# A change to a kernel

A Trainium2 kernel in Tile. Each change is traced through the code before it is run; then its result is given, and at the end why.

## The inputs

From the reference program:

~~~python
D_MODEL = 1024
BATCH = 1
SEQ = 256
DEPTH = 1
N_MEM = 256
EPS = 1e-6
NEG = -1e30
A_HEADS = 16
A_HEAD_DIM = 64
A_WIDTH = A_HEADS * A_HEAD_DIM
MOBA_BLOCK = 256
MOBA_TOPK = 3
MOBA_Q_CHUNK = 32
ROPE_THETA = 10000.0
B_HEADS = 8
B_KEY_DIM = 128
B_VAL_DIM = D_MODEL // B_HEADS
B_KEY_WIDTH = B_HEADS * B_KEY_DIM
B_VAL_WIDTH = B_HEADS * B_VAL_DIM
HGRN_CHUNK = 64
X_HEADS = 4
X_HEAD_DIM = D_MODEL // X_HEADS
FFN_HIDDEN = ((8 * D_MODEL + 3 * 256 - 1) // (3 * 256)) * 256
IN_WIDTHS = (A_WIDTH, A_WIDTH, A_WIDTH, B_KEY_WIDTH, B_KEY_WIDTH, B_VAL_WIDTH, B_VAL_WIDTH, D_MODEL, D_MODEL)
IN_WIDTH = A_WIDTH * 3 + B_KEY_WIDTH * 2 + B_VAL_WIDTH * 2 + D_MODEL * 2
DEPTH_2 = 2
N_MIXERS = 4
HEAD_DIM = 64
Q_BLOCK = 128
D_FF = 2816
NEG_2 = -1e30
FORCE = 1e9
NSA_HQ = 16
NSA_HKV = 4
CMP_BLOCK = 32
CMP_STRIDE = 16
CMP_HIDDEN = 256
SEL_BLOCK = 64
SEL_TOPK = 16
NSA_WINDOW = 512
NSA_IN = NSA_HQ * HEAD_DIM + 6 * NSA_HKV * HEAD_DIM + 3 * NSA_HQ
DIFF_H = 8
GDN_H = 8
def setup_inputs(seed=0):
    out = dict(first_inputs(seed))
    for name, value in second_inputs(seed + 1).items():
        if name != "x":
            out[name + "_2"] = value
    return out
def setup_inputs(seed=0):
    import zlib
    import numpy as np
    out = dict(_drawn_inputs(seed))
    spreads = {}
    factors = {'norm_mix_g': 3.833,
     'hgrn_norm_g': 5.602,
     'norm_x_g': 8.0,
     'norm_mem_g': 8.0,
     'norm_ffn_g': 2.885,
     'ffn1_norm_2': 4.095,
     'mix_norm_2': 2.791,
     'ffn2_norm_2': 5.061,
     'nsa_q_norm_2': 8.0,
     'nsa_k_norm_2': 8.0,
     'nsa_cmp_pos_2': 7.91,
     'diff_q_norm_2': 5.183,
     'diff_k_norm_2': 6.27,
     'diff_subln_2': 6.478}
    for name, (base, spread) in spreads.items():
        noise = np.random.default_rng([zlib.crc32(name.encode()), seed]).standard_normal(out[name].shape)
        drawn = base * np.exp(spread * noise) if base else spread * noise
        out[name] = __import__('jax').numpy.asarray(drawn.astype(out[name].dtype))
    for name, factor in factors.items():
        out[name] = (out[name] * factor).astype(out[name].dtype)
    return out
~~~

## The kernel

This version passes the check below. Parts that the changes do not touch are left out, as marked.

~~~python
# ... lines 1 to 6 stand in the diff
from concourse import mybir
from concourse._compat import with_exitstack
F32 = mybir.dt.float32
F32R = mybir.dt.float32r
I32 = mybir.dt.int32
I8 = mybir.dt.int8
# ... lines 13 to 15 left out
P = 128
S = 256
D = 1024
EPS = 1e-6
BIG = 3.0e38
LAM_INIT = 0.8 - 0.6 * math.exp(-0.3)
HG_LEVELS = (64, 32, 16, 8, 4, 2, 1)
def shape_constants():
# ... lines 24 to 39 left out
    for tt, st in ((0, 0), (1, 0), (1, 1)):
        d = (tt * P + rows) - (st * P + np.arange(P)[None, :])
        blocks.append(np.where(d >= 0, d.astype(np.float64), 1e30))
    ndist = -np.concatenate(blocks, 1).astype(np.float32)
# ... lines 44 to 47 left out
    for tt in range(2):
# ... lines 49 to 56 left out
    ident = np.eye(P, dtype=np.float32)
    small = np.concatenate([freq, np.broadcast_to(np.concatenate([inv16, inv8, slope]), (P, 48))], 1).astype(np.float32)
    return {"c_ident": ident, "c_small": np.ascontiguousarray(small), "c_dist": np.ascontiguousarray(ndist),
            "c_cmp": np.ascontiguousarray(cmpb), "c_seg": np.ascontiguousarray(hg), "c_sel": np.ascontiguousarray(sel)}
def split_terms(value, bits, n):
    out = []
    for k in range(n):
# ... lines 64 to 68 left out
        out.append(c)
        value -= c
    return out
@with_exitstack
def tile_kernel(ctx: ExitStack, tc: tile.TileContext, A, out):
    nc = tc.nc
# ... lines 75 to 87 stand in the diff
        return ctx.enter_context(tc.tile_pool(name=name, bufs=bufs, **kw))
    cpool = pool("consts")
    rawp = pool("raw")
    splitp = pool("split")
    bigp = pool("big")
# ... lines 93 to 100 left out
    def big(shape, dt=F32, s="big"):
        return bigp.tile(shape, dt, name=nm(s), tag="B", bufs=NBIG)
    class Feat:
        def __init__(self, s, dt=F32):
            self.s, self.dt, self.t = s, dt, {}
        def tile(self, i):
            if i not in self.t:
                self.t[i] = big([P, 4, S], self.dt, self.s)
# ... lines 109 to 111 left out
        def pair(self, c):
            return self.tile(c // 4)[:, c % 4:c % 4 + 2, :].rearrange("p c t -> p (c t)")
    class Tok:
        def __init__(self, s, dt=F32):
            self.s, self.dt, self.t = s, dt, {}
        def tile(self, i):
            if i not in self.t:
                self.t[i] = big([P, 2, 512], self.dt, self.s)
            return self.t[i]
        def __call__(self, tt, a, n):
# ... lines 122 to 129 stand in the diff
    def tn(shape, s, bufs=4, dt=F32):
        return tiny.tile(shape, dt, name=nm(s), tag=s, bufs=bufs)
    def bank(s="at"):
        tag = "S" if s in BS else "T"
        return psat.tile([P, 512], F32, name=nm(s), tag=tag, bufs=2)
# ... lines 135 to 138 left out
    xsrc = A["x"][0].rearrange("(t p) d -> p t d", p=P)
    ident = cpool.tile([P, P], F32, name="ident")
# ... lines 141 to 143 left out
    nc.scalar.dma_start(ident, A["c_ident"])
    nc.scalar.dma_start(gr0, A["norm_mix_g"][0].rearrange("(c p) -> c p", p=P))
# ... lines 146 to 153 left out
    GC = {"norm_mix_g": 192}
    def gc(name, k=0):
        c = GC[name] + k
        return gcol[:, c:c + 1]
# ... lines 158 to 179 left out
    def transpose_gains():
        tp = bank("gt")
# ... lines 182 to 187 left out
        V.tensor_scalar(yi, ms.bitcast(I32), 1, None, op0=ALU.logical_shift_right)
        V.tensor_scalar(yi, yi, -1.0, float(0x5F3759DF), op0=ALU.mult, op1=ALU.add)
        y = yi.bitcast(F32)
        for _ in range(3):
# ... lines 192 to 197 left out
    def sumsq_half(src, tt, n, ss, pin=lambda ins: ins):
        j = wk([P, 512], "sq", 2)
        pin(SC.activation(j, src(tt, n * 512, 512), AF.Square, accum_out=ss[:, 2 * tt + n:2 * tt + n + 1]))
    def finish_rstd(ss, k=None):
        ms = tn([P, 2], "ms", 4)
        V.tensor_reduce(ms, ss.rearrange("p (t n) -> p t n", n=2), AX.X, ALU.add)
        V.tensor_scalar(ms, ms, 1.0 / D, EPS, op0=ALU.mult, op1=ALU.add)
        r = rsqrt(ms, 2)
        k = tn([P, 2], "rstd", 8) if k is None else k
        V.tensor_copy(k, r)
        return k
    pending = []
    hold = [0]
    def defer(fn, age=1):
        pending.append([age, fn])
    def tick():
# ... lines 214 to 220 stand in the diff
    def now(fn, age=0):
        fn(lambda ins: ins)
    def transposed_pair(src, c0, hi, lo, g, when=now, age=2):
        def f(pin):
            tp = bank("xt")
            for cc in range(2):
                for tt in range(2):
                    pin(T.transpose(tp[:, cc * 256 + tt * P:cc * 256 + (tt + 1) * P],
                                    src(tt, (c0 + cc) * P, P), ident))
            if g is None:
                split_evac(tp, hi.pair(c0), lo.pair(c0))
            else:
                for cc in range(2):
                    c = c0 + cc
                    src_ps = tp[:, cc * 256:(cc + 1) * 256]
                    SC.activation(hi(c), src_ps, AF.Copy, scale=g(c))
                    V.scalar_tensor_tensor(lo(c), src_ps, g(c), f32(hi(c)), op0=ALU.mult, op1=ALU.subtract)
        when(f, age)
# ... lines 239 to 241 left out
    def split_evac(ps, hi, lo):
        SC.activation(hi, ps, AF.Copy)
        V.tensor_tensor(lo, ps, f32(hi), ALU.subtract)
# ... lines 245 to 267 left out
    def proj(xT, w, nchunks, evac, lead=False, rows=None, pre=None, final=False):
        hi, lo = xT
        kc = w.shape[0] // P
        rows = rows or rows_of(w)
        units = [(k, min(4, kc - k)) for k in range(0, kc, 4)]
        def products(o, c, tt, h, l):
# ... lines 274 to 280 stand in the diff
            T.matmul(o, b, h, start=False, stop=(c == kc - 1))
        groups = [[n] for n in range(len(nchunks))]
        if lead and len(nchunks) > 1:
            groups = [[0, 1]] + groups[2:]
        for grp in groups:
# ... lines 286 to 289 left out
            for k0, nk in units:
                for n in grp:
                    early = (pre or {}).pop((k0, n), None)
# ... lines 293 to 310 left out
                    if k0 + nk == kc:
                        for tt in range(2):
                            for c, h, l in parts:
                                products(ps[n, tt][:, :wd], c, tt, h, l)
                            evac(n, tt, ps[n, tt])
                    yield
    def unit(g):
        while next(g, None) == "part":
            pass
    def run(*gens):
        for g in gens:
            for _ in g:
                pass
    def weave(main, fill, rate=None, at=()):
        acc = 0.0
        for i, _ in enumerate(main):
            acc += at.count(i + 1) if rate is None else rate
            while acc >= 1.0:
                unit(fill)
# ... lines 330 to 341 stand in the diff
        res = {}
        ss = tn([P, 4], "ss", 4)
        def evac(n, tt, ps):
            xs = x[:, tt, n * 512:(n + 1) * 512]
            V.scalar_tensor_tensor(xs, ps, alpha, xs, op0=ALU.mult, op1=ALU.add)
            if g is None:
                nc.sync.dma_start(out[0, tt * P:(tt + 1) * P, n * 512:(n + 1) * 512], xs)
                return
            if tt == 1:
                if "x" not in res:
                    res["x"] = new_xT(s)
                transposed_half(xa, n, res["x"][0], res["x"][1], g, defer)
                if n == 1:
                    res["r"] = tn([P, 2], "rstd", 8)
                def f(pin):
                    for t2 in range(2):
                        sumsq_half(xa, t2, n, ss)
                    if n == 1:
                        finish_rstd(ss, res["r"])
                defer(f)
        return proj(xT, w, cols(0, D), evac, lead, rows, final=g is None), res
# ... lines 363 to 365 left out
    def ffn(xT, rs, w_in, w_out, alpha, g, s):
# ... lines 367 to 370 left out
        def evac(n, tt, ps):
            s_ = wk([P, 256], "silu", 2)
            SC.activation(s_, ps[:, 0:256], AF.Silu, scale=rs[:, tt:tt + 1])
            h = wk([P, 256], "hid", 6)
            V.scalar_tensor_tensor(h, ps[:, 256:512], rs[:, tt:tt + 1], s_, op0=ALU.mult, op1=ALU.mult)
            hs[n, tt] = h
            if tt == 1:
                def f(pin):
                    tp = bank("ht")
                    for cc in range(2):
                        for t2 in range(2):
                            pin(T.transpose(tp[:, cc * 256 + t2 * P:cc * 256 + (t2 + 1) * P],
                                            hs[n, t2][:, cc * P:(cc + 1) * P], ident))
                    split_evac(tp, hh.pair(2 * n), hl.pair(2 * n))
                defer(f)
        run(proj((xT[0], xT[1]), w_in,
                 [[(n * 256, 256), (nF + n * 256, 256)] for n in range(nF // 256)], evac, lead=True))
        return finish(residual((hh, hl), w_out, alpha, g, s, lead=False))
    def to_T(src, blocks, dst, scale=None, age=2):
        def part(b):
            def f(pin):
                tp = bank("tT")
# ... lines 393 to 399 left out
    def segment_norm(ps2, rs, nseg, extra=None):
        w = nseg * 64
        ss = tn([P, 2, nseg], "sseg", 3)
        for tt in range(2):
            sq = wk([P, 512], "sq", 2)
            SC.activation(sq[:, :w], ps2[tt], AF.Square, scale=rs[:, tt:tt + 1])
            V.tensor_reduce(ss[:, tt, :], sq[:, :w].rearrange("p (s w) -> p s w", w=64), AX.X, ALU.add)
        sf = ss.rearrange("p t s -> p (t s)")
        V.tensor_scalar(sf, sf, 1.0 / 64, EPS, op0=ALU.mult, op1=ALU.add)
        r = rsqrt(sf, 2 * nseg).rearrange("p (t s) -> p t s", t=2)
        for tt in range(2):
            if extra is None:
                V.tensor_scalar(r[:, tt, :], r[:, tt, :], rs[:, tt:tt + 1], None, op0=ALU.mult)
            else:
                V.scalar_tensor_tensor(r[:, tt, :], r[:, tt, :], rs[:, tt:tt + 1], extra, op0=ALU.mult, op1=ALU.mult)
        return r
# ... lines 416 to 450 stand in the diff
    def evac_copy(dst, src):
        flip[0] ^= 1
        if flip[0]:
            SC.activation(dst, src, AF.Copy)
        else:
# ... lines 456 to 468 stand in the diff
    nc.sync.dma_start(x[:, :, 512:1024], xsrc[:, :, 512:1024])
    xT1 = xT1h, xT1l = new_xT("x1")
    g1 = lambda c: gc("norm_mix_g", c)
    tp = bank("gt")
    T.transpose(tp[:, 0:8], gr0, ident[:8, :8])
    V.tensor_copy(gcol[:, 192:200], tp[:, 0:8])
    transposed_half(xa, 0, xT1h, xT1l, g1)
    evac_1 = []
    qkv = proj(xT1, w_in, [[(c, 512)] for c in (2048, 2560, 0, 1024, 512, 1536)], lambda *a: evac_1[0](*a), lead=True,
               pre=pre)
    unit(qkv)
    transposed_half(xa, 1, xT1h, xT1l, g1)
    unit(qkv)
    ss1 = tn([P, 4], "ss", 4)
    for n in range(2):
        for tt in range(2):
# ... lines 485 to 489 left out
    for tt in range(2):
# ... lines 491 to 495 left out
        V.tensor_scalar(kk, kk, MAGIC, MAGIC, op0=ALU.add, op1=ALU.subtract)
# ... lines 497 to 502 left out
    SC.activation(cs, ang, AF.Sin, scale=0.5)
# ... lines 504 to 506 left out
    for tt in range(2):
# ... lines 508 to 510 left out
    qTa, kTa, va = Feat("qTa"), Feat("kTa"), Tok("va")
    roped = {}
    def evac_qkv(n, tt, ps):
# ... lines 514 to 516 left out
        kind, half = n % 2, n // 2 - 1
# ... lines 518 to 527 left out
        if tt == 1:
            dst = (qTa, kTa)[kind]
            c0 = 4 * half
# ... lines 531 to 533 left out
    ndist = cpool.tile([P, 384], F32, name="ndist")
# ... lines 535 to 548 left out
    for _ in range(4):
        unit(qkv)
    causal = cpool.tile([P, 384], F32, name="causal")
# ... lines 552 to 554 left out
    SC.activation(lbl[0], lbl[0], AF.Tanh, scale=0.5)
    V.tensor_scalar(lc, lbl[0], -0.25, 0.25, op0=ALU.mult, op1=ALU.add)
    late(SC.activation(seg, st0, AF.Copy))
    late(SC.activation(seg1, st1, AF.Copy))
    late(V.tensor_copy(sel, st2))
    for _ in range(2):
        unit(qkv)
    transpose_gains()
    gx = cpool.tile([P, 16], F32, name="gx")
    for i in range(3):
        V.tensor_tensor(gx[:, i:i + 1], gc("nsa_q"), gc("nsa_k", i), ALU.mult)
    V.tensor_tensor(gx[:, 3:4], gc("diff_q"), gc("diff_k"), ALU.mult)
    V.tensor_scalar(gx[:, 4:5], gc("diff_subln_2"), 1.0 - LAM_INIT, None, op0=ALU.mult)
    V.tensor_tensor(gx[:, 8:16], gcol[:, GC["final_norm_g"]:GC["final_norm_g"] + 8],
                    gcol[:, GC["ffn1_norm_2"]:GC["ffn1_norm_2"] + 8], ALU.mult)
    flush()
    oTah, oTal = new_xT("oa")
    def attn_a():
# ... lines 573 to 595 stand in the diff
    for a in amats:
        G.memset(a, 0.0)
    ssb = tn([P, 2, 8], "ssb", 1)
    yTh, yTl = new_xT("yb")
    ga = Tok("ga")
    def silu_tanh(ps, tt, dst):
        th = wk([P, 512], "th", 2)
        SC.activation(th, ps, AF.Tanh, scale=rsh[:, tt:tt + 1])
        z = wk([P, 512], "zz", 2)
        SC.activation(z, ps, AF.Copy, scale=rs1[:, tt:tt + 1])
        V.scalar_tensor_tensor(dst, th, 1.0, z, op0=ALU.add, op1=ALU.mult)
    def evac_gate(g):
        def f(n, tt, ps):
            SC.activation(g(tt, n * 512, 512), ps, AF.Tanh, scale=rsh[:, tt:tt + 1])
# ... lines 610 to 612 left out
        V.scalar_tensor_tensor(g, g, 1.0, ps, op0=ALU.add, op1=ALU.mult)
    class Hgrn:
# ... lines 615 to 651 left out
        def evac_q(self, _, tt, ps):
# ... lines 653 to 655 left out
            if tt == 1:
                to_T(lambda i, t2: self.tok["q", t2][:, i * P:(i + 1) * P], 4,
                     lambda b: self.qT[:, b:b + 2, :].rearrange("p c t -> p (c t)"),
                     scale=0.5 * 128 ** -0.5)
# ... lines 660 to 663 left out
        def head(self, hh_):
            hd = 4 * self.n + hh_
            cs_ = slice(hh_ * P, (hh_ + 1) * P)
            qT, kT = self.qT[:, hh_, :], self.kT[:, hh_, :]
# ... lines 668 to 712 left out
            for tt in range(2):
                j = wk([P, P], "ax", 2)
                SC.activation(j, o[:, tt * P:(tt + 1) * P], AF.Square, accum_out=ssb[:, tt, hd:hd + 1])
            V.tensor_tensor(self.og[:, :, cs_], o[:, 0:2 * P].rearrange("p (t c) -> p t c", t=2), self.og[:, :, cs_],
                            ALU.mult)
            yield
        def finish(self):
            n = self.n
            ms = tn([P, 2, 4], "msd", 2)
            V.tensor_scalar(ms, ssb[:, :, 4 * n:4 * n + 4], 1.0 / P, EPS, op0=ALU.mult, op1=ALU.add)
            rb = rsqrt(ms.rearrange("p t h -> p (t h)"), 8)
            V.tensor_scalar(rb, rb, 0.5, None, op0=ALU.mult)
            for tt in range(2):
                yv = self.og[:, tt, :].rearrange("p (h v) -> p h v", v=P)
                V.tensor_tensor(yv, yv, rb[:, tt * 4:tt * 4 + 4, None].to_broadcast([P, 4, P]), ALU.mult)
            transposed_half(lambda tt, a, w: self.og[:, tt, a % 512:a % 512 + w], n, yTh, yTl,
                            lambda c: gc("hgrn_norm_g", c))
    hg0 = Hgrn(0)
# ... lines 731 to 737 stand in the diff
        yield from proj(xT1, w_in, cols(7168, 8192), evac_gate(ga))
        yield from proj((oTah, oTal), A["w_br_attn"][0], cols(0, D), evac_ya)
        yield from hg1.project()
    weave(hg0.heads(), fill0(), 1.25)
    flush()
    mem = Tok("mem")
    msrc = A["mem"][0].rearrange("(t p) d -> p t d", p=P)
    for n in range(2):
        nc.gpsimd.dma_start(mem.tile(n), msrc[:, :, n * 512:(n + 1) * 512])
    mTh, mTl, rsm = load_norm_T(mem, lambda c: gc("norm_mem_g", c), "mT")
    kTm, vm = Feat("kTm"), Tok("vm")
    def evac_kv(n, tt, ps):
        if n >= 2:
            SC.activation(vm(tt, (n - 2) * 512, 512), ps, AF.Copy, scale=rsm[:, tt:tt + 1])
            return
        kt = wk([P, 512], "tok", 4)
        SC.activation(kt, ps, AF.Copy, scale=rsm[:, tt:tt + 1])
# ... lines 755 to 762 left out
        for _ in range(4):
# ... lines 764 to 769 left out
        V.scalar_tensor_tensor(g, g, 1.0, ps, op0=ALU.add, op1=ALU.mult)
# ... lines 771 to 790 left out
    def attn_x():
        for h in range(4):
# ... lines 793 to 797 left out
            nb = tn([P, 2], "nb", 6)
            V.tensor_reduce(nb, ps.rearrange("p (t m) -> p t m", t=2), AX.X, ALU.max, negate=True)
            p = wk([P, 2, S], "px", 2)
            sm = tn([P, 2], "sum", 6)
            for tt in range(2):
                SC.activation(p[:, tt, :], ps[:, tt * S:(tt + 1) * S], AF.Exp, bias=nb[:, tt:tt + 1],
                              accum_out=sm[:, tt:tt + 1])
            ri = tn([P, 2], "ri", 6)
# ... lines 806 to 808 left out
            tp = bank("tx")
# ... lines 810 to 812 left out
            pT = wk([P, 2, S], "pTx", 2)
# ... lines 814 to 837 left out
    for tt in range(2):
# ... lines 839 to 846 left out
    xh, xl, rs = ffn((x1h, x1l), rsA, A["ffn1_w_in_2"][0], A["ffn1_w_out_2"][0], 0.5,
                     lambda c: gc("mix_norm_2", c), "xa")
    nw = A["nsa_w_in_2"][0]
    kc2 = big([P, 4, S], F32, "kc2")
    vc2 = big([P, 4, S], F32, "vc2")
    gates = cpool.tile([P, 2, 4, 2, 2, 3], F32, name="gates")
    rs2h = tn([P, 2], "rs2h", 1)
# ... lines 854 to 856 left out
    nc.gpsimd.dma_start(cmpb, A["c_cmp"])
    qTn = Feat("qTn")
    zc, psz, kTs, vsw = {}, {}, {}, {}
    def seg_T(ps2, nseg, dup, r2, dst, scale=None):
        zt = []
        for tt in range(2):
            z = wk([P, 512], "tok", 4)
            src = ps2[tt].rearrange("p (h d) -> p h d", d=64)
            if dup:
                V.tensor_tensor(z.rearrange("p (h two d) -> p h two d", two=2, d=64),
                                src[:, :, None, :].to_broadcast([P, nseg, 2, 64]),
                                r2[:, tt, :, None, None].to_broadcast([P, nseg, 2, 64]), ALU.mult)
            else:
                V.tensor_tensor(z.rearrange("p (h d) -> p h d", d=64), src,
# ... lines 871 to 879 stand in the diff
            if tt == 1:
                for b in range(4):
                    tp = bank("kc")
                    for t2 in range(2):
                        T.transpose(tp[:, t2 * P:(t2 + 1) * P], zc[t2][:, b * P:(b + 1) * P], ident)
                    dst = kc2 if b < 2 else vc2
                    h0 = 2 * (b % 2)
                    V.tensor_copy(dst[0:64, h0, :], tp[0:64, 0:256])
# ... lines 888 to 918 stand in the diff
        nc.sync.dma_start(r, A["nsa_cmp_w1_2"][0, kv, k * 512:(k + 1) * 512, :].rearrange("(c p) n -> p c n", p=P))
        return r
    def compress(w1):
        w2 = wk([P, 2, 2, 64], "w2", 1)
        xb = []
        for kv, src in enumerate((kc2, vc2)):
            nc.gpsimd.dma_start(w2[:, kv], A["nsa_cmp_w2_2"][0, kv].rearrange("(c p) n -> p c n", p=P))
            z = big([P, 16, 4, 16], F32, "xb")
            V.memset(z[:, :, :, 15], 0.0)
            pc = GC["pos"] + kv * 16
            for h in range(4):
                V.tensor_tensor(z[:, :, h, 0:15],
                                bass.AP(tensor=src.tensor, offset=src.offset + h * S,
                                        ap=[src.ap[0], [2, 16], [16, 15]]),
                                gcol[:, pc:pc + 16, None].to_broadcast([P, 16, 15]), ALU.add)
# ... lines 934 to 944 left out
        V.tensor_scalar(t, t, 0.044715, 1.0, op0=ALU.mult, op1=ALU.add)
        V.tensor_tensor(t, t, u, ALU.mult)
        SC.activation(t, t, AF.Tanh, scale=math.sqrt(2.0 / math.pi))
        V.scalar_tensor_tensor(u, t, 1.0, u, op0=ALU.add, op1=ALU.mult)
        yield
        tp = bank("cht")
# ... lines 951 to 956 left out
        po = bank("co")
# ... lines 958 to 967 left out
        for d2 in range(2):
            V.tensor_scalar(kn[:, d2 * 64:d2 * 64 + 64], po[:, 0:64], rk, 0.5, op0=ALU.mult, op1=ALU.mult)
        vcB = cmp["v"] = wk([P, 4, 64], "vcB", 1)
        V.memset(vcB, 0.0)
        for hk in range(4):
            V.tensor_scalar(vcB[hk * 32:hk * 32 + 32, hk, :], po[hk * 32:hk * 32 + 32, 64:128], 0.5, None, op0=ALU.mult)
        yield
        tp = bank("kct")
        T.transpose(tp[:, 0:P], kn, ident)
        kcB = cmp["k"] = wk([P, 4, 2, 16], "kcB", 1)
        V.memset(kcB, 0.0)
        for par in range(2):
            r = slice(par * 64, par * 64 + 64)
            SC.activation(kcB[r, :, par, :], tp[r, 0:P].rearrange("p (h n) -> p h n", n=32)[:, :, 0:16], AF.Copy,
# ... lines 982 to 992 stand in the diff
                        psc[:, 0:256].rearrange("p (t a n) -> p t a n", t=2, a=8),
                        slope[:, None, 8 * m:8 * m + 8, None].to_broadcast([P, 2, 8, 16]), ALU.mult)
        V.tensor_tensor(scf, scf, cmpb[:, m * 256:(m + 1) * 256], ALU.add)
        mx = tn([P, 16], "cmx", 1)
        V.tensor_reduce(mx, sc_, AX.X, ALU.max)
        V.tensor_scalar(mx, mx, -1e29, None, op0=ALU.max)
        V.tensor_tensor(sc_, sc_, mx[:, :, None].to_broadcast([P, 16, 16]), ALU.subtract)
        SC.activation(scf, scf, AF.Exp)
        V.tensor_reduce(mx, sc_, AX.X, ALU.add)
        V.tensor_scalar(mx, mx, 0.5, None, op0=ALU.max)
        V.reciprocal(mx, mx)
        mv = mx.rearrange("p (t h r) -> p t h r", t=2, h=4)
        V.tensor_tensor(mv, mv, gates[:, :, :, m, :, 0], ALU.mult)
        V.tensor_tensor(pcp[:, :, :, :, 0:16].rearrange("p r t h n -> p (t h) r n"),
                        sc_.rearrange("p (a r) n -> p a r n", r=2),
# ... lines 1008 to 1056 stand in the diff
    w1 = [[], []]
    for k in range(4):
        for kv_ in range(2):
            w1[kv_].append(load_w1(kv_, k))
        unit(nsa_in)
# ... lines 1062 to 1078 stand in the diff
    xh, xl, rs = ffn((xh, xl), rs, A["ffn1_w_in_2"][1], A["ffn1_w_out_2"][1], 0.5,
                     lambda c: gc("mix_norm_2", 8 + c), "xd")
    lam = wk([P, 4, 64], "lam", 1)
    nc.gpsimd.dma_start(lam, A["diff_lambda_2"][0].rearrange("l d -> (l d)").partition_broadcast(P)
                        .rearrange("p (l d) -> p l d", l=4))
    ls = tn([P, 4], "ls", 1)
    jl = wk([P, 64], "jl", 1)
    for i in range(2):
        late(V.scalar_tensor_tensor(jl, lam[:, 2 * i, :], 1.0, lam[:, 2 * i + 1, :], op0=ALU.mult, op1=ALU.mult,
                                    accum_out=ls[:, i:i + 1]))
    SC.activation(ls[:, 2:4], ls[:, 0:2], AF.Exp)
    nlam = tn([P, 1], "nlam", 1)
    V.tensor_tensor(nlam, ls[:, 3:4], ls[:, 2:3], ALU.subtract)
    V.tensor_scalar(nlam, nlam, -LAM_INIT, None, op0=ALU.add)
    qTd, kTd, vd = Feat("qTd"), Feat("kTd"), Tok("vd")
    def evac_diff(n, tt, ps):
        h, kind = dchunks[n]
        psz["d", n, tt] = ps
        if kind == 2:
            SC.activation(vd(tt, h * 512, 512), ps, AF.Copy, scale=rs[:, tt:tt + 1])
        elif tt == 1:
            ps2 = [psz["d", n, t2] for t2 in range(2)]
            if kind == 0:
                seg_T(ps2, 8, False, segment_norm(ps2, rs, 8, inv8[:, 8 * h:8 * h + 8]), lambda b: qTd.pair(4 * h + b))
            else:
                seg_T(ps2, 8, False, segment_norm(ps2, rs, 8), lambda b: kTd.pair(4 * h + b), scale=gx[:, 3:4])
    dchunks = ((0, 0), (0, 2), (0, 1), (1, 0), (1, 1), (1, 2))
    diff_in = proj((xh, xl), A["diff_w_in_2"][0], [[(k * 1024 + h * 512, 512)] for h, k in dchunks], evac_diff,
                   lead=True)
    odh, odl = new_xT("od")
    ob = Tok("obd")
    ssd = tn([P, 2, 8], "ssd", 1)
# ... lines 1111 to 1132 stand in the diff
            act_copy(ob.both(h * P, P), o[:, 0:2 * P].rearrange("p (t c) -> p t c", t=2))
            if h % 2:
                ms = tn([P, 2, 2], "msd2", 2)
                V.tensor_scalar(ms, ssd[:, :, h - 1:h + 1], 1.0 / P, EPS, op0=ALU.mult, op1=ALU.add)
                rd = rsqrt(ms.rearrange("p t h -> p (t h)"), 4)
# ... lines 1138 to 1151 stand in the diff
NRAW = 3
NSPLIT = 3
NW2K = 11
_INS = ["x", "mem", "positions", "norm_mix_g", "w_in", "hgrn_lb_logits", "hgrn_norm_g", "w_br_attn", "w_br_hgrn",
        "w_out", "norm_x_g", "norm_mem_g", "wq_x", "wkv_x", "wo_x", "norm_ffn_g", "w_ffn_in", "w_ffn_out",
        "final_norm_g", "ffn1_norm_2", "ffn1_w_in_2", "ffn1_w_out_2", "mix_norm_2", "ffn2_norm_2", "ffn2_w_in_2",
        "ffn2_w_out_2", "nsa_w_in_2", "nsa_w_out_2", "nsa_q_norm_2", "nsa_k_norm_2", "nsa_cmp_pos_2",
        "nsa_cmp_w1_2", "nsa_cmp_w2_2", "diff_w_in_2", "diff_w_out_2", "diff_q_norm_2", "diff_k_norm_2",
        "diff_lambda_2", "diff_subln_2"]
def build(nc, inputs):
    import concourse.tile as _tile
# ... lines 1163 to 1179 left out
~~~

## The check

Each version is built for the chip and then run in the instruction-level simulator with its race detector on. The run must end, and the outputs must be finite and agree with the reference within bounds. A version can fail by a data race, a semaphore race, a deadlock, NaN or inf, wrong values, a read of memory that it has not written, or a refusal by the build. The simulator fills memory that was never written with NaN and refuses most reads of bytes that still belong to an earlier tile. Tile gives a tile its slot at its first write; tiles of one tag take their slots in the order in which the code first writes them, while other ready work may be reordered; a deadlock over slots is found when the kernel is built.

## Change 1, to the kernel above

~~~diff
--- before.py
+++ after.py
@@ -1,6 +1,6 @@
 import math
-from contextlib import ExitStack
-from itertools import islice
+from contextlib import ExitStack, contextmanager
+from itertools import chain, islice
 import numpy as np
 import concourse.bass as bass
 import concourse.tile as tile
@@ -75,13 +75,22 @@
     V, SC, G = nc.vector, nc.scalar, nc.gpsimd
     late = tc.keep_in_program_order
     class Tensor:
-        strict = False
+        state = None
+        def queue(self, ins):
+            if self.state == "rest":
+                late(ins)
+            elif self.state == "first":
+                self.state = "rest"
+            return ins
         def matmul(self, *a, **k):
-            ins = nc.tensor.matmul(*a, **k)
-            return late(ins) if self.strict else ins
+            return self.queue(nc.tensor.matmul(*a, **k))
         def transpose(self, *a):
-            ins = nc.tensor.transpose(*a)
-            return late(ins) if self.strict else ins
+            return self.queue(nc.tensor.transpose(*a))
+        @contextmanager
+        def group(self):
+            self.state = "first"
+            yield
+            self.state = None
     T = Tensor()
     def pool(name, bufs=1, space=None):
         kw = {} if space is None else {"space": space}
@@ -122,8 +131,8 @@
             return self.tile(a // 512)[:, tt, a % 512:a % 512 + n]
         def both(self, a, n):
             return self.tile(a // 512)[:, :, a % 512:a % 512 + n]
+    W1K = {"cu", "ct", "cse"}
     W2K = {"lam", "sq", "tok", "ta", "tb", "th", "zz", "px", "pTx", "csc"}
-    W1K = {"cu", "ct", "cse"}
     def wk(shape, s, bufs, dt=F32):
         tag, bufs = ("w2k", NW2K) if s in W2K else ("hid", 6) if s in W1K else (s, bufs)
         return work.tile(shape, dt, name=nm(s), tag=tag, bufs=bufs)
@@ -214,7 +223,7 @@
         for p in pending:
             p[0] -= 1
         if pending and pending[0][0] <= 0:
-            pending.pop(0)[1]((lambda ins: ins) if T.strict else late)
+            pending.pop(0)[1](late)
     def flush():
         while pending:
             pending.pop(0)[1](lambda ins: ins)
@@ -274,7 +283,7 @@
             a = hi(c)[:, tt * P:(tt + 1) * P]
             b = lo(c)[:, tt * P:(tt + 1) * P]
             first = T.matmul(o, a, h, start=(c == 0), stop=False)
-            if hold[0] and not T.strict:
+            if hold[0]:
                 late(first)
                 hold[0] -= 1
             T.matmul(o, a, l, start=False, stop=False)
@@ -330,12 +339,9 @@
                 acc -= 1.0
         run(fill)
     def weave_parts(main, fill, after):
-        T.strict = True
         for i, _ in enumerate(main):
-            for _ in range(after[i] if i < len(after) else 0):
+            for _ in range(after[i]):
                 next(fill, None)
-        run(fill)
-        T.strict = False
     def cols(lo_, hi_, step=512):
         return [[(c, min(step, hi_ - c))] for c in range(lo_, hi_, step)]
     def residual(xT, w, alpha, g, s, lead=True, rows=None):
@@ -416,35 +422,36 @@
     BLOCKS = ((0, 128), (128, 384))
     def scores_pair(q, k):
         banks = [bank("sc") for _ in range(2)]
+        with T.group():
+            for tt, (a, b) in enumerate(BLOCKS):
+                for h2 in (1, 0):
+                    r = slice(h2 * 64, h2 * 64 + 64)
+                    T.matmul(banks[h2][:, a:b], q[r, tt * P:(tt + 1) * P], k[r, 0:(tt + 1) * P], start=True, stop=True)
+        return banks
+    def softmax_pair(q, k, bias, mscales):
+        p = wk([P, 2, 384], "p", 2)
+        sm = tn([P, 2, 2], "sump", 4)
+        for h2, ps in enumerate(scores_pair(q, k)):
+            nb = tn([P, 2], "nb", 6)
+            for tt, (a, b) in enumerate(BLOCKS):
+                V.tensor_tensor_reduce(p[:, h2, a:b], ps[:, a:b], bias[:, a:b], -mscales[h2], BIG, ALU.add, ALU.min,
+                                       nb[:, tt:tt + 1])
+                SC.activation(p[:, h2, a:b], p[:, h2, a:b], AF.Exp, scale=-1.0, bias=nb[:, tt:tt + 1],
+                              accum_out=sm[:, h2, tt:tt + 1])
+        ri = tn([P, 2, 2], "rip", 4)
+        V.reciprocal(ri, sm)
+        return p, ri
+    def scale_pair(p, r):
         for tt, (a, b) in enumerate(BLOCKS):
-            for h2 in (1, 0):
-                r = slice(h2 * 64, h2 * 64 + 64)
-                T.matmul(banks[h2][:, a:b], q[r, tt * P:(tt + 1) * P], k[r, 0:(tt + 1) * P], start=True, stop=True)
-        return banks
-    def softmax_causal(ps, bias, mscale):
-        p = wk([P, 384], "p", 4)
-        nb = tn([P, 2], "nb", 6)
-        sm = tn([P, 2], "sum", 6)
-        for tt, (a, b) in enumerate(BLOCKS):
-            V.tensor_tensor_reduce(p[:, a:b], ps[:, a:b], bias[:, a:b], -mscale, BIG, ALU.add, ALU.min,
-                                   nb[:, tt:tt + 1])
-            SC.activation(p[:, a:b], p[:, a:b], AF.Exp, scale=-1.0, bias=nb[:, tt:tt + 1],
-                          accum_out=sm[:, tt:tt + 1])
-        return p, sm
-    def scale_rows(p, r):
-        for tt, (a, b) in enumerate(BLOCKS):
-            V.tensor_scalar(p[:, a:b], p[:, a:b], r[:, tt:tt + 1], None, op0=ALU.mult)
+            V.tensor_tensor(p[:, :, a:b], p[:, :, a:b], r[:, :, tt:tt + 1].to_broadcast([P, 2, b - a]), ALU.mult)
     def pipeline(n, soft, trans, apply):
-        ps = {0: soft(0)}
+        ps = soft(0)
         yield
-        pTs = {}
-        for i in range(n + 1):
-            if i < n:
-                pTs[i] = trans(i, ps.pop(i))
+        for i in range(n):
+            pT = trans(ps)
             if i + 1 < n:
-                ps[i + 1] = soft(i + 1)
-            if i:
-                apply(i - 1, pTs.pop(i - 1))
+                ps = soft(i + 1)
+            apply(i, pT)
             yield
     flip = [0]
     tokk = {}
@@ -456,13 +463,17 @@
             V.tensor_copy(dst, src)
     def act_copy(dst, src):
         SC.activation(dst, src, AF.Copy)
-    def transpose_p(p, evac=evac_copy):
-        tp = bank("pT")
-        for b in range(3):
-            T.transpose(tp[:, b * P:(b + 1) * P], p[:, b * P:(b + 1) * P], ident)
-        pT = wk([P, 384], "pT", 6)
-        evac(pT, tp[:, 0:384])
-        return pT
+    def transpose_p(ps, evac=evac_copy):
+        tps = [bank("pT") for _ in ps]
+        with T.group():
+            for tp, p in reversed(list(zip(tps, ps))):
+                for b in range(3):
+                    T.transpose(tp[:, b * P:(b + 1) * P], p[:, b * P:(b + 1) * P], ident)
+        pTs = {}
+        for i in reversed(range(len(ps))):
+            pTs[i] = wk([P, 384], "pT", 6)
+            evac(pTs[i], tps[i][:, 0:384])
+        return pTs
     w_in = A["w_in"][0]
     pre = {(0, 0): load_weights(rows_of(w_in), 0, 4, cols(2048, 2560)[0], 1, lambda: nc.sync.dma_start(
         x[:, :, 256:512], xsrc[:, :, 256:512]))}
@@ -573,23 +584,18 @@
         def soft(pair):
             if pair == 4:
                 flush()
-            ps = []
-            for bk in scores_pair(qTa(pair), kTa(pair)):
-                p, sm = softmax_causal(bk, causal, 0.125)
-                ri = tn([P, 2], "ri", 6)
-                V.reciprocal(ri, sm)
-                scale_rows(p, ri)
-                ps.append(p)
-            return ps
+            p, ri = softmax_pair(qTa(pair), kTa(pair), causal, (0.125, 0.125))
+            scale_pair(p, ri)
+            return [p[:, h2] for h2 in range(2)]
         def apply(pair, pTs):
             o = bank("o")
-            for st, (a, b) in enumerate(((0, 256), (256, 384))):
-                for h2 in range(2):
-                    h = 2 * pair + h2
-                    T.matmul(o[h2 * 64:h2 * 64 + 64, a // 2:256], va(st, h * 64, 64), pTs[h2][:, a:b],
-                             start=(st == 0), stop=(st == 1))
+            with T.group():
+                for st, (a, b) in enumerate(((0, 256), (256, 384))):
+                    for h2 in range(2):
+                        T.matmul(o[h2 * 64:h2 * 64 + 64, a // 2:256], va(st, (2 * pair + h2) * 64, 64),
+                                 pTs[h2][:, a:b], start=(st == 0), stop=(st == 1))
             split_evac(o[:, 0:256], oTah(pair), oTal(pair))
-        yield from pipeline(8, soft, lambda _, ps: [transpose_p(p) for p in ps], apply)
+        yield from pipeline(8, soft, transpose_p, apply)
     rsh = cpool.tile([P, 2], F32, name="rsh")
     V.tensor_scalar(rsh, rs1, 0.5, None, op0=ALU.mult)
     amats = [cpool.tile([P, 2, P], F32, name=f"amat{i}") for i in range(2)]
@@ -731,7 +737,9 @@
     def fill_a():
         yield from qkv
         yield from hg0.project()
-    weave_parts(attn_a(), fill_a(), [3, 2, 3, 2, 3, 2, 3, 2, 1, 0])
+    fa = fill_a()
+    weave_parts(attn_a(), fa, [2, 2, 2, 3, 2, 3, 2, 3, 2])
+    run(fa)
     flush()
     hg1 = Hgrn(1)
     def fill0():
@@ -871,9 +879,18 @@
                                 r2[:, tt, :, None].to_broadcast([P, nseg, 64]), ALU.mult)
             zt.append(z)
         to_T(lambda i, t2: zt[t2][:, i * P:(i + 1) * P], 4, dst, scale=scale, age=3)
+    def keys_nsa(br, ps2):
+        kT = kTs[br] = big([P, 4, S], F32, "kTs")
+        seg_T(ps2, 4, True, segment_norm(ps2, rs, 4),
+              lambda b: kT[:, b:b + 2, :].rearrange("p c t -> p (c t)"), scale=gx[:, br + 1:br + 2])
+    def values_nsa(br, tt, ps):
+        if tt == 0:
+            vsw[br] = wk([P, 2, 256], "vsw", 2)
+        SC.activation(vsw[br][:, tt, :], ps, AF.Copy, scale=rs[:, tt:tt + 1])
     def evac_nsa(n, tt, ps):
         psz[n, tt] = ps
-        if n == 0:
+        kind = nsa_chunks[n][0]
+        if kind == "c":
             z = wk([P, 512], "tok", 4)
             SC.activation(z, ps, AF.Copy, scale=rs[:, tt:tt + 1])
             zc[tt] = z
@@ -888,31 +905,28 @@
                     SC.activation(dst[64:128, h0, 0:255], tp[0:64, 1:256], AF.Copy)
                     V.tensor_copy(dst[0:64, h0 + 1, :], tp[64:128, 0:256])
                     SC.activation(dst[64:128, h0 + 1, 0:255], tp[64:128, 1:256], AF.Copy)
-        elif n in (2, 3, 4):
-            br = min(n - 2, 1)
-            if n != 3:
-                if tt == 0:
-                    vsw[br] = wk([P, 2, 256], "vsw", 2)
-                v0 = 256 if n == 2 else 0
-                SC.activation(vsw[br][:, tt, :], ps[:, v0:v0 + 256], AF.Copy, scale=rs[:, tt:tt + 1])
-            else:
-                if tt == 0:
-                    V.tensor_scalar(rs2h, rs, 0.5, None, op0=ALU.mult)
-                gv = gates[:, tt].rearrange("p h m r k -> p (h m r k)")
-                SC.activation(gv, ps[:, 256:304], AF.Tanh, scale=rs2h[:, tt:tt + 1])
-                V.tensor_scalar(gv, gv, 0.5, 0.5, op0=ALU.mult, op1=ALU.add)
-            if tt == 1 and n != 4:
-                ps2 = [psz[n, t2][:, 0:256] for t2 in range(2)]
-                kT = kTs[br] = big([P, 4, S], F32, "kTs")
-                seg_T(ps2, 4, True, segment_norm(ps2, rs, 4),
-                      lambda b: kT[:, b:b + 2, :].rearrange("p c t -> p (c t)"), scale=gx[:, br + 1:br + 2])
+        elif kind == "kg":
+            if tt == 0:
+                V.tensor_scalar(rs2h, rs, 0.5, None, op0=ALU.mult)
+            gv = gates[:, tt].rearrange("p h m r k -> p (h m r k)")
+            SC.activation(gv, ps[:, 256:304], AF.Tanh, scale=rs2h[:, tt:tt + 1])
+            V.tensor_scalar(gv, gv, 0.5, 0.5, op0=ALU.mult, op1=ALU.add)
+            if tt == 1:
+                keys_nsa(0, [psz[n, t2][:, 0:256] for t2 in range(2)])
+        elif kind == "vk":
+            values_nsa(0, tt, ps[:, 0:256])
+            if tt == 1:
+                keys_nsa(1, [psz[n, t2][:, 256:512] for t2 in range(2)])
+        elif kind == "v":
+            values_nsa(1, tt, ps[:, 0:256])
         elif tt == 1:
-            m = 0 if n == 1 else 1
+            m = int(kind[1])
             ps2 = [psz[n, t2] for t2 in range(2)]
             seg_T(ps2, 8, False, segment_norm(ps2, rs, 8, inv16[:, 8 * m:8 * m + 8]), lambda b: qTn.pair(4 * m + b))
     qcols = [[(hk * 256 + m * 128, 128) for hk in range(4)] for m in range(2)]
-    nsa_in = proj((xh, xl), nw, [[(1024, 512)], qcols[0], [(1536, 512)], [(2048, 256), (2560, 48)], [(2304, 256)],
-                                 qcols[1]], evac_nsa, lead=True)
+    nsa_chunks = [("c", [(1024, 512)]), ("q0", qcols[0]), ("kg", [(1536, 256), (2560, 48)]),
+                  ("vk", [(1792, 512)]), ("v", [(2304, 256)]), ("q1", qcols[1])]
+    nsa_in = proj((xh, xl), nw, [c for _, c in nsa_chunks], evac_nsa, lead=True)
     cmp = {}
     def load_w1(kv, k):
         r = big([P, 4, 256], F32, "w1")
@@ -982,11 +996,12 @@
                           scale=gx[r, 0:1])
     def compressed_branch(m):
         psc = bank("cs")
-        for tt in range(2):
-            for hk in range(4):
-                c0 = (tt * 4 + hk) * 32
-                T.matmul(psc[:, c0:c0 + 32], qTn(4 * m + hk)[:, tt * P:(tt + 1) * P],
-                         cmp["k"][:, hk].rearrange("p r n -> p (r n)"), start=True, stop=True)
+        with T.group():
+            for tt in range(2):
+                for hk in range(4):
+                    c0 = (tt * 4 + hk) * 32
+                    T.matmul(psc[:, c0:c0 + 32], qTn(4 * m + hk)[:, tt * P:(tt + 1) * P],
+                             cmp["k"][:, hk].rearrange("p r n -> p (r n)"), start=True, stop=True)
         sc_ = wk([P, 16, 16], "cse", 1)
         scf = sc_.rearrange("p a n -> p (a n)")
         V.tensor_tensor(sc_.rearrange("p (t a) n -> p t a n", t=2),
@@ -1008,49 +1023,61 @@
                         mx.rearrange("p (a r) -> p a r", r=2)[:, :, :, None].to_broadcast([P, 8, 2, 16]), ALU.mult)
         yield
         tp = bank("pct")
-        for par in range(2):
-            for tt in range(2):
-                T.transpose(tp[:, par * 256 + tt * P:par * 256 + (tt + 1) * P],
-                            pcp[:, par, tt].rearrange("p h n -> p (h n)"), ident)
+        with T.group():
+            for par in range(2):
+                for tt in range(2):
+                    T.transpose(tp[:, par * 256 + tt * P:par * 256 + (tt + 1) * P],
+                                pcp[:, par, tt].rearrange("p h n -> p (h n)"), ident)
         pcT = wk([P, 2, S], "pTx", 2)
         V.tensor_copy(pcT.rearrange("p r t -> p (r t)"), tp)
         yield pcT
     pcp = wk([P, 2, 2, 4, 32], "pcp", 1)
     V.memset(pcp, 0.0)
     onh, onl = new_xT("on")
-    def attn_n(m):
-        held, pc, cb = {}, [], compressed_branch(m)
+    def attn_n(m, pc=None):
+        held = {}
         def soft(j):
             hk, br = divmod(j, 2)
-            ps = []
-            for par, bk in enumerate(scores_pair(qTn(4 * m + hk), kTs[br][:, hk, :])):
-                p, sm = softmax_causal(bk, ndist, 2.0 ** (-8.0 * (4 * hk + 2 * m + par + 1) / 16))
-                ri = tn([P, 2], "ri", 6)
-                V.reciprocal(ri, sm)
-                V.tensor_tensor(ri, ri, gates[:, :, hk, m, par, 1 + br], ALU.mult)
-                scale_rows(p, ri)
-                ps.append(p)
-            if j == 1:
-                next(cb)
-            return ps
+            if (m, j) == (0, 1):
+                flush()
+            p, ri = softmax_pair(qTn(4 * m + hk), kTs[br][:, hk, :], ndist,
+                                 [2.0 ** (-8.0 * (4 * hk + 2 * m + par + 1) / 16) for par in range(2)])
+            V.tensor_tensor(ri, ri, gates[:, :, hk, m, :, 1 + br].rearrange("p t r -> p r t"), ALU.mult)
+            scale_pair(p, ri)
+            return [p[:, par] for par in range(2)]
         def apply(j, pTs):
             hk, br = divmod(j, 2)
-            if j == 0:
-                pc.append(next(cb))
             held[br] = pTs
             if br == 0:
                 return
             o = bank("on")
-            for br in range(2):
-                for st, (a, b) in enumerate(((0, 256), (256, 384))):
+            with T.group():
+                for br in (1, 0):
+                    for st, (a, b) in enumerate(((0, 256), (256, 384))):
+                        for par in range(2):
+                            T.matmul(o[par * 64:par * 64 + 64, a // 2:256], vsw[br][:, st, hk * 64:(hk + 1) * 64],
+                                     held[br][par][:, a:b], start=(br == 1 and st == 0),
+                                     stop=(pc is None and br == 0 and st == 1))
+                if pc is not None:
                     for par in range(2):
-                        T.matmul(o[par * 64:par * 64 + 64, a // 2:256], vsw[br][:, st, hk * 64:(hk + 1) * 64],
-                                 held[br][par][:, a:b], start=(br == 0 and st == 0), stop=False)
-            for par in range(2):
-                T.matmul(o[par * 64:par * 64 + 64, 0:256], cmp["v"][:, hk, :], pc[0][:, par, :],
-                         start=False, stop=True)
-            split_evac(o[:, 0:256], onh(4 * m + hk), onl(4 * m + hk))
-        yield from pipeline(8, soft, lambda _, ps: [transpose_p(p, act_copy) for p in ps], apply)
+                        T.matmul(o[par * 64:par * 64 + 64, 0:256], cmp["v"][:, hk, :], pc[:, par, :],
+                                 start=False, stop=True)
+            if pc is None:
+                SC.activation(part_o[:, hk, :], o[:, 0:256], AF.Copy)
+            else:
+                split_evac(o[:, 0:256], onh(4 * m + hk), onl(4 * m + hk))
+        yield from pipeline(8, soft, lambda ps: transpose_p(ps, act_copy), apply)
+    def join_compressed(pc):
+        for h0 in (0, 2):
+            o = bank("on")
+            with T.group():
+                for hk in (h0, h0 + 1):
+                    for par in range(2):
+                        T.matmul(o[par * 64:par * 64 + 64, (hk - h0) * S:(hk - h0 + 1) * S], cmp["v"][:, hk, :],
+                                 pc[:, par, :], start=True, stop=True)
+            po = part_o[:, h0:h0 + 2, :].rearrange("p c t -> p (c t)")
+            V.tensor_tensor(po, po, o, ALU.add)
+            split_evac(po, onh.pair(h0), onl.pair(h0))
     def steps(g, n):
         for _ in range(n):
             unit(g)
@@ -1062,17 +1089,34 @@
     steps(nsa_in, 2)
     flush()
     cg = compress(w1)
-    for _ in range(4):
+    def fill_n():
+        next(cg)
+        yield from islice(nsa_in, 4)
+        next(cg)
+        yield from islice(nsa_in, 4)
+        next(cg)
+        yield from islice(nsa_in, 2)
         next(cg, None)
-        unit(nsa_in)
-    next(cg, None)
+        yield from nsa_in
+    part_o = big([P, 4, S], F32, "po")
+    cb = [compressed_branch(m) for m in range(2)]
+    fn = fill_n()
+    for i, _ in enumerate(attn_n(0)):
+        for _ in range((4, 4, 1, 1, 1, 1, 0, 0, 0)[i]):
+            next(fn, None)
+        if i == 6:
+            next(cb[0])
+    run(fn)
+    join_compressed(next(cb[0]))
     flush()
-    weave_parts(attn_n(0), nsa_in, [1, 0, 1, 0, 1, 0, 1, 0, 0, 0])
-    flush()
+    next(cb[1])
     w_o = A["nsa_w_out_2"][0]
     out_g, out_r = residual((onh, onl), w_o, 1.0, lambda c: gc("ffn2_norm_2", c), "xb",
                             rows=lambda k0, nk: w_o.rearrange("(h g p) n -> g p h n", g=2, p=P)[k0 // 4])
-    weave_parts(attn_n(1), islice(out_g, 4), [1, 0, 0, 1, 0, 0, 1, 0, 0, 1])
+    fo = islice(out_g, 4)
+    pc1 = next(cb[1])
+    weave_parts(attn_n(1, pc1), fo, [0, 0, 1, 0, 1, 0, 1, 0, 0])
+    run(fo)
     xh, xl, rs = finish((out_g, out_r))
     xh, xl, rs = ffn((xh, xl), rs, A["ffn2_w_in_2"][0], A["ffn2_w_out_2"][0], 0.5,
                      lambda c: gc("ffn1_norm_2", 8 + c), "xc")
@@ -1111,22 +1155,21 @@
     def attn_d(n):
         def soft(i):
             h = 4 * n + i
-            (p0, s0), (p1, s1) = [softmax_causal(bk, ndist, 2.0 ** -(h + 1)) for bk in scores_pair(qTd(h), kTd(h))]
-            r0 = tn([P, 2], "ri", 6)
-            V.reciprocal(r0, s0)
-            r1_ = tn([P, 2], "ri", 6)
-            V.reciprocal(r1_, s1)
-            V.tensor_scalar(r1_, r1_, nlam, None, op0=ALU.mult)
-            scale_rows(p1, r1_)
+            p, r = softmax_pair(qTd(h), kTd(h), ndist, (2.0 ** -(h + 1), 2.0 ** -(h + 1)))
+            V.tensor_scalar(r[:, 1, :], r[:, 1, :], nlam, None, op0=ALU.mult)
             for tt, (a, b) in enumerate(BLOCKS):
-                V.scalar_tensor_tensor(p0[:, a:b], p0[:, a:b], r0[:, tt:tt + 1], p1[:, a:b], op0=ALU.mult, op1=ALU.add)
-            return p0
-        def apply(i, pT):
+                V.tensor_scalar(p[:, 1, a:b], p[:, 1, a:b], r[:, 1, tt:tt + 1], None, op0=ALU.mult)
+                V.scalar_tensor_tensor(p[:, 0, a:b], p[:, 0, a:b], r[:, 0, tt:tt + 1], p[:, 1, a:b],
+                                       op0=ALU.mult, op1=ALU.add)
+            return [p[:, 0]]
+        def apply(i, pTs):
             h = 4 * n + i
+            pT = pTs[0]
             o = bank("od")
-            T.matmul(o[:, 0:P], pT[:, 0:128], vd(0, h * P, P), start=True, stop=True)
-            T.matmul(o[:, P:2 * P], pT[:, 128:256], vd(0, h * P, P), start=True, stop=False)
-            T.matmul(o[:, P:2 * P], pT[:, 256:384], vd(1, h * P, P), start=False, stop=True)
+            with T.group():
+                T.matmul(o[:, 0:P], pT[:, 0:128], vd(0, h * P, P), start=True, stop=True)
+                T.matmul(o[:, P:2 * P], pT[:, 128:256], vd(0, h * P, P), start=True, stop=False)
+                T.matmul(o[:, P:2 * P], pT[:, 256:384], vd(1, h * P, P), start=False, stop=True)
             for tt in range(2):
                 j = wk([P, P], "ax", 2)
                 SC.activation(j, o[:, tt * P:(tt + 1) * P], AF.Square, accum_out=ssd[:, tt, h:h + 1])
@@ -1138,14 +1181,21 @@
                 ov = ob.both((h - 1) * P, 2 * P).rearrange("p t (h v) -> p t h v", v=P)
                 V.tensor_tensor(ov, ov, rd.rearrange("p (t h) -> p t h", t=2)[:, :, :, None].to_broadcast([P, 2, 2, P]),
                                 ALU.mult)
-                transposed_pair(ob, h - 1, odh, odl, lambda c: gx[:, 4:5], defer, 2 if h > 4 else 3)
-        yield from pipeline(4, soft, lambda _, p: transpose_p(p, V.tensor_copy), apply)
+                transposed_pair(ob, h - 1, odh, odl, lambda c: gx[:, 4:5], defer, 2)
+        yield from pipeline(4, soft, lambda ps: transpose_p(ps, V.tensor_copy), apply)
     steps(diff_in, 6)
     flush()
-    weave_parts(attn_d(0), diff_in, [3, 2, 2, 2, 1, 0])
+    weave_parts(attn_d(0), diff_in, [2, 2, 2, 2, 2])
     flush()
     out_g, out_r = residual((odh, odl), A["diff_w_out_2"][0], 1.0, lambda c: gc("ffn2_norm_2", 8 + c), "xe")
-    weave_parts(attn_d(1), islice(out_g, 4), [1, 0, 0, 1, 0, 0])
+    def fill_d():
+        yield from diff_in
+        flush()
+        yield from islice(out_g, 4)
+    fd = fill_d()
+    weave_parts(attn_d(1), fd, [2, 1, 1, 0, 0])
+    run(fd)
+    flush()
     xh, xl, rs = finish((out_g, out_r))
     ffn((xh, xl), rs, A["ffn2_w_in_2"][1], A["ffn2_w_out_2"][1], 0.5, None, "out")
 NBIG = 20
~~~

### Trace

1. Hunks in order.
   - Imports: `contextmanager` and `chain`; `chain` has no printed use.
   - `Tensor`: `strict` becomes `group()`, where the first PE instruction is free and the rest go through `late`.
   - `W1K` moves one line up. `tick` always pins with `late`. `products` drops the strict test on `hold`.
   - `weave_parts` indexes `after[i]` unguarded and no longer drains `fill`.
   - `softmax_pair` and `scale_pair`: one `p` tile [P,2,384], bufs 2, plus tiny tags `sump` and `rip`.
   - `pipeline`: one yield fewer, and apply no longer lags by a trip.
   - `transpose_p` takes a list and fills its banks in reverse order.
   - NSA columns are regrouped under `nsa_chunks`. `compress` moves inside attention through `fill_n`. Half m=0 goes through `part_o` (tag B) and `join_compressed`.
   - `attn_d` is rewritten; `fill_d` carries the tail of `diff_in` into attn_d(1).

2. Could `after[i]` overrun? `pipeline(n,…)` yields once, then n times: 9 for n=8 and 5 for n=4. The attn_a list has 9 entries, the attn_n(0) tuple 9, the attn_n(1) list 9, and both attn_d lists 5. Every index is in range, and each caller now drains its own fill with `run` (`diff_in` through `fill_d`).

3. Slots of `p`. Old: 4 × 1536 = 6144 B. New: 2 × 3072 = 6144 B. Trip i: `trans(ps)` reads tile i, `soft(i+1)` writes tile i+1, and the next trip transposes tile i+1 before `soft(i+2)` needs the slot of tile i. The readers of tile i, its transposes, are traced earlier, so two slots are enough. Tag `pT` has 6: attn_n holds 2 from j=0 and 2 from j=1 until apply(1). Then j=2 takes the last two or freed ones. No cycle.

4. PSUM in `transpose_p`. Two `pT` banks are filled by six transposes, `tps[1]` first, before either copy. The tag has 2 buffers, and earlier banks are read by code traced earlier. The copies run in the same reverse order. `scores_pair` sends the two row halves to different banks (`banks[h2]`). The Trainium skill's PSUM page forbids different row tiles in one bank at the same time, and that separation is kept.

5. Shapes in `softmax_pair`. `sm[:, h2, tt:tt+1]` is written for all four (h2,tt) pairs before `V.reciprocal(ri, sm)`. `r[:, :, tt:tt+1].to_broadcast([P, 2, b - a])` matches `p[:, :, a:b]`. In attn_n the gate slice `gates[:, :, hk, m, :, 1 + br]` is (t,r), and `"p t r -> p r t"` turns it to the (r,t) layout of `ri`. The factors land on the right rows.

6. Is attn_a's second half ready at pair 4? Eight qkv units are traced beforehand (2 + 4 + 2), finishing chunks 0–3. Chunks 4 and 5 are four units. Old uses such as `islice(out_g, 4)`, for the two units readable before m=1 exists, fit two parts a unit, hence eight parts; the inner yields are left out. Before soft(4) the fills are 2+2+2+3 = 9, and `if pair == 4: flush()` runs the deferred transposes.

7. NSA columns. Selected k is 1536, selected v 1792, window k 2048, window v 2304, gates 2560. `kg` takes 1536:1792 and 48 gates at ps 256:304. `vk` covers 1792:2304, so ps 0:256 is selected v and 256:512 window k. `v` is 2304. `keys_nsa` and `values_nsa` use br 0/1 accordingly, and `gx[:, br+1]` is unchanged. Correct.

8. Order in attn_n(0). Before it, six units finish chunks c, q0 and kg, then `flush()`. So soft(0) has `qTn(0)`, `kTs[0]` and the gates. At yield 0, four parts finish vk: `vsw[0]`, with the write of `kTs[1]` deferred. soft(1) starts with `flush()`, so `kTs[1]` is written before its read. At yield 1, four parts finish `v`, so `vsw[1]` exists before apply(1), the first reader. Yields 2–5 take one part each: q1. The total is 12 = 6 units × 2.

9. Does `compress` finish? Calls: three bare and one with a default, at yields 0, 1, 2 and 4. `cmp["k"]` is read from yield 6 in `next(cb[0])`. Two of its yields are printed; lines 934–944 and 951–967 are left out, so the count, and any bank held over a hidden yield, cannot be settled here. The four calls match the old loop of four before its fifth call.

10. Tag B, 20 slots. Around xb: xh/xl 4, kc2/vc2 2, w1 8, qTn 1, kTs[0] 1, xb 2 = 18. `kTs[1]` makes 19, `part_o` 20. The second qTn tile would be 21 if nothing were freed, but kc2 and vc2 are last read in the printed `V.tensor_tensor(z…)` of the first compress call, traced earlier. At most 19 of these are then live with qTn's second tile; onh/onl start in `join_compressed`, after w1 and xb have had their last reads too. No slot deadlock from these.

11. Accumulation. With br in (1,0), `start=(br == 1 and st == 0)` opens all 256 columns on each 64-partition half, and later products add. No matmul with `stop` addresses columns 0:128 when pc is None; the skill states that `last_mm` has no observable effect on hardware. `join_compressed` writes four disjoint regions per bank, each a single start matmul, so a bit clear loses no partial sum. Its `V.tensor_tensor(po, po, o, ALU.add)` has one PSUM input, which is legal. po then feeds `onh.pair(0)` and `onh.pair(2)`, chunks 0–3, as the first output unit expects.

12. Branch m=1. `run(fn)` and `flush()` precede `next(cb[1])`, so `qTn(4..7)` is written. `pcp` is rewritten after cb[0]'s transposes were traced, an ordinary tracked dependence. `pc1` is taken before attn_n(1).

13. attn_d. Chunks 0–2 are done after six units. The ten parts in attn_d(0) finish chunks 3 and 4 (q and k of the second half) plus half of chunk 5, then `flush()`. soft(0) of n=1 reads only q and k. The two parts at yield 0 write `vd` for that half before apply(0). `fill_d` starts `out_g` only after `diff_in`, so in trace order their PSUM uses do not overlap. A final `flush()` makes sure that odh's last pairs are written before `finish`.

14. New tiny tags: 2 × 4 × 32 B, small; the pool total is left out. `state` is reset at each group's end, and no generator yields inside one.

15. No printed line gives a fault. The riskiest new read is `kTs[1]` in soft(1), closed by `if (m, j) == (0, 1): flush()` after the four parts of `vk`. Remaining doubt lies in the unseen yields of `compress` and `proj`. Forecast: the version should pass.

Verdict before the run: it passes the check (chance of passing: 82 in 100).

### Result

The version passed the check.

## Why change 1 passed

A near version read memory that it had not written, or went out of bounds:

~~~text
RuntimeError: Attempt to read data for sbuf tensor kTd2555_12451 (id: 2020) accessed memory that's potentially conflicting with
  - hl2169_10562 (line 111, id: 1699)
~~~

From that version to this one:

~~~diff
--- before.py
+++ after.py
@@ -1187,4 +1187,5 @@
     flush()
     weave_parts(attn_d(0), diff_in, [2, 2, 2, 2, 2])
+    flush()
     out_g, out_r = residual((odh, odl), A["diff_w_out_2"][0], 1.0, lambda c: gc("ffn2_norm_2", 8 + c), "xe")
     def fill_d():
~~~

The place most likely to break is the second diff half's keys. `attn_d(0)` weaves ten parts of `diff_in`, which finish the two chunks `(1, 0)` and `(1, 1)` and half of `(1, 2)`. Finishing a chunk does not write `qTd` or `kTd`: `seg_T` ends in `to_T(..., age=3)`, whose parts write the transposed tile only when a pending entry is run. `attn_d(1)` calls `soft(0)`, which reads `qTd(h)` and `kTd(h)` with h = 4, before its first yield, so before `fd` takes any part.

The passing version runs `flush()` straight after `weave_parts(attn_d(0), diff_in, [2, 2, 2, 2, 2])`, so those writes are traced first. The near version differs only by that `flush()`. The other one, inside `fill_d`, comes after `diff_in` is exhausted, which is after `soft(0)`. The message fits: a read of a `kTd` tile found bytes still belonging to an `hl` tile. That the tile is the second one, kTd(4) onward, is likely; the message gives no column.

The deciding rules are that Tile places a tile at its first write and that the simulator refuses bytes of an earlier tile; both come from the check's description. Which pending entries `tick` had already run cannot be read, since its callers are left out.

On a chip. No chip run of this version is shown, and a pass in the simulator leaves that open.

The trace in hindsight. The forecast was right. Step 13 decided this place: it counted ten parts, named the `flush()` after them and noted that `soft(0)` "reads only q and k", though without saying that the `flush()` performs the deferred key writes. Step 15 instead put the chief risk on `kTs[1]`, a read of the same kind guarded by its own `flush()`. Steps 6 and 9 rested on left-out yields of `proj` and `compress`, as they said. The pass settles that `cmp["k"]` exists when read and that the tag B slots of step 10 do not deadlock.

To carry over. When projections are woven into attention and their transposes are deferred, check that a flush stands between the last fill of one half and the first score read of the next, because a finished chunk is not yet a written tile.
